# A change to a kernel

A Trainium2 kernel in Tile for eight cores. Each change is traced through the code before it is run; then its result is given, and at the end why.

## The inputs

From the reference program:

~~~python
D_MODEL = 1024
BATCH = 1
SEQ = 512
DEPTH = 2
CHUNK = 64
N_META = 16
BLOCK_Q = 128
N_PAD = BLOCK_Q - N_META
N_MIXERS = 2
D_FF = 2816
RMS_EPS = 1e-6
NEG_INF = -1e30
DA_HEADS = 8
DA_HEAD_DIM = D_MODEL // DA_HEADS // 2
DA_V_DIM = 2 * DA_HEAD_DIM
DA_QK_WIDTH = DA_HEADS * 2 * DA_HEAD_DIM
DA_IN_WIDTH = 2 * DA_QK_WIDTH + DA_HEADS * DA_V_DIM
GLA_HEADS = 4
GLA_KEY_WIDTH = D_MODEL // 2
GLA_VAL_WIDTH = D_MODEL
GLA_DK = GLA_KEY_WIDTH // GLA_HEADS
GLA_DV = GLA_VAL_WIDTH // GLA_HEADS
GLA_GATE_RANK = 16
GLA_GATE_NORM = 16.0
GLA_IN_WIDTH = 2 * GLA_KEY_WIDTH + 2 * GLA_VAL_WIDTH + GLA_GATE_RANK
N_A = (DEPTH + 1) // 2
N_B = DEPTH // 2
kernel_name = "hybrid_diffattn_gla_macaron"
_drawn_inputs = setup_float32
def setup_float32(seed: int = 0) -> dict:
    key = jax.random.key(0)
    ks = jax.random.split(key, 24)
    nrm = lambda k, shape, fan_in: jax.random.normal(k, shape, jnp.float32) * fan_in ** -0.5
    gain = lambda k, shape: 1.0 + 0.02 * jax.random.normal(k, shape, jnp.float32)
    return {
        "x": jax.random.normal(ks[0], (BATCH, SEQ, D_MODEL), jnp.float32),
        "meta": jax.random.normal(ks[1], (N_META, D_MODEL), jnp.float32),
        "ffn1_norm": gain(ks[2], (DEPTH, D_MODEL)),
        "ffn1_w_in": nrm(ks[3], (DEPTH, D_MODEL, 2 * D_FF), D_MODEL),
        "ffn1_w_out": nrm(ks[4], (DEPTH, D_FF, D_MODEL), D_FF),
        "mix_norm": gain(ks[5], (DEPTH, D_MODEL)),
        "ffn2_norm": gain(ks[6], (DEPTH, D_MODEL)),
        "ffn2_w_in": nrm(ks[7], (DEPTH, D_MODEL, 2 * D_FF), D_MODEL),
        "ffn2_w_out": nrm(ks[8], (DEPTH, D_FF, D_MODEL), D_FF),
        "da_w_in": nrm(ks[9], (N_A, D_MODEL, DA_IN_WIDTH), D_MODEL),
        "da_lambda": 0.1 * jax.random.normal(ks[10], (N_A, 4, DA_HEAD_DIM), jnp.float32),
        "da_subln": gain(ks[11], (N_A, DA_V_DIM)),
        "da_w_out": nrm(ks[12], (N_A, DA_HEADS * DA_V_DIM, D_MODEL), DA_HEADS * DA_V_DIM),
        "gla_w_in": nrm(ks[13], (N_B, D_MODEL, GLA_IN_WIDTH), D_MODEL),
        "gla_w_gate2": nrm(ks[14], (N_B, GLA_GATE_RANK, GLA_KEY_WIDTH), GLA_GATE_RANK),
        "gla_b_gate2": 0.1 * jax.random.normal(ks[15], (N_B, GLA_KEY_WIDTH), jnp.float32),
        "gla_norm": gain(ks[16], (N_B, GLA_DV)),
        "gla_w_out": nrm(ks[17], (N_B, GLA_VAL_WIDTH, D_MODEL), GLA_VAL_WIDTH),
        "final_norm": gain(ks[18], (D_MODEL,)),
    }
def setup_float32(seed=0):
    import zlib
    import numpy as np
    out = dict(_drawn_inputs(seed))
    spreads = {}
    factors = {'ffn1_norm': 3.421,
     'ffn2_norm': 5.683,
     'da_subln': 3.152,
     'gla_b_gate2': 2.676,
     'gla_norm': 6.579,
     'final_norm': 2.907}
    for name, (base, spread) in spreads.items():
        noise = np.random.default_rng([zlib.crc32(name.encode()), seed]).standard_normal(out[name].shape)
        drawn = base * np.exp(spread * noise) if base else spread * noise
        out[name] = __import__('jax').numpy.asarray(drawn.astype(out[name].dtype))
    for name, factor in factors.items():
        out[name] = (out[name] * factor).astype(out[name].dtype)
    return out
def setup_inputs():
    return {k: jnp.asarray(v).astype(jnp.bfloat16) for k, v in setup_float32(0).items()}
~~~

## The kernel

This version passes the check below. Parts that the changes do not touch are left out, as marked.

~~~python
from concourse import mybir
import concourse.bass as bass
from concourse.masks import make_identity
BF = mybir.dt.bfloat16
F32 = mybir.dt.float32
ACT = mybir.ActivationFunctionType
ALU = mybir.AluOpType
AX = mybir.AxisListType
ENG = mybir.EngineType
GROUPS = [list(range(8))]
CORES = ("core_a", "core_b", "hbm")
EPS = 1e-6
D, NT, FF, HC = 1024, 8, 2816, 352
PIECES = [(0, 128, 2), (128, 128, 0), (256, 128, 0), (384, 128, 0)]
LAM_INIT = 0.2
def input_shard_spec():
    return {
        "ffn1_w_out": (None, CORES, None),
        "ffn2_w_out": (None, CORES, None),
        "da_w_out": (None, CORES, None),
        "gla_w_out": (None, CORES, None),
        "gla_w_gate2": (None, None, ("core_a", "core_b")),
        "gla_b_gate2": (None, ("core_a", "core_b")),
    }
class Kernel:
    def __init__(self, tc, ins, outs):
        self.tc, self.nc, self.ins, self.out = tc, tc.nc, ins, outs[0]
    def bank(self, cols=512, dt=F32):
        return self.ps.tile([128, cols], dt, name="bk", tag="bk")
    def constants_first(self):
        nc, c = self.nc, self.cp
        self.ident = c.tile([128, 128], BF, name="ident")
        make_identity(nc, self.ident[:])
        self.mhalf = c.tile([128, 1], F32, name="mhalf")
        nc.vector.memset(self.mhalf[:], -0.5)
        self.ones = c.tile([128, 128], BF, name="ones")
        nc.vector.memset(self.ones[:], 1.0)
    def constants(self):
        nc, c = self.nc, self.cp
        self.suf = c.tile([128, 128], BF, name="suf")
# ... lines 41 to 46 left out
        for nm, v in (("epsD", D * EPS), ("epsA", 128 * EPS), ("epsG", 256 * EPS)):
            t = c.tile([128, 1], F32, name=nm)
            nc.gpsimd.memset(t[:], v)
            setattr(self, nm, t)
        self.ind = c.tile([128, 2], BF, name="ind")
# ... lines 52 to 54 left out
        self.mq = c.tile([128, 128], BF, name="mq")
        nc.gpsimd.memset(self.mq[:], 0.0)
        self.mk = c.tile([128, 64], BF, name="mk")
# ... lines 58 to 61 left out
    def gains_first(self):
        nc, c = self.nc, self.cp
        self.grow1 = c.tile([16, 128], BF, name="grow1")
        nc.scalar.dma_start(out=self.grow1[:], in_=self.ins["ffn1_norm"].rearrange("l (k p) -> (l k) p", p=128))
        self.g = c.tile([128, 64], F32, name="gains")
        self.gi = {}
        for i, nm in enumerate(("ffn1_norm", "mix_norm", "ffn2_norm")):
            for l in range(2):
                self.gi[nm, l] = 16 * i + 8 * l
        self.gi["final", 0] = 48
    def gains_first_apply(self):
        nc = self.nc
        gp = self.bank(128, BF)
        nc.tensor.transpose(gp[:, 0:16], self.grow1[:], self.ident[0:16, 0:16])
        nc.vector.tensor_scalar(out=self.g[:, 0:16], in0=gp[:, 0:16], scalar1=32.0, scalar2=None, op0=ALU.mult)
    def gains(self):
        nc, c, ins = self.nc, self.cp, self.ins
        pid = self.pid
        self.grow2 = rows = c.tile([48, 128], BF, name="grow2")
        nc.vector.memset(rows[:], 0.0)
        view = lambda a: a.rearrange("l (k p) -> (l k) p", p=128)
        nc.sync.dma_start(out=rows[0:16, :], in_=view(ins["mix_norm"]))
        nc.sync.dma_start(out=rows[16:32, :], in_=view(ins["ffn2_norm"]))
        nc.sync.dma_start(out=rows[32:40, :], in_=ins["final_norm"].rearrange("(k p) -> k p", p=128))
        nc.sync.dma_start(out=rows[40:41, :], in_=ins["da_subln"][0:1, :])
        gview = ins["gla_norm"][0:1, :]
        nc.sync.dma_start(out=rows[41:42, :], in_=gview[:, bass.ds((pid % 2) * 128, 128)])
        self.lp = c.tile([128, 4, 64], BF, name="lp")
        nc.sync.dma_start(out=self.lp[:], in_=ins["da_lambda"][0].partition_broadcast(128))
    def gains_apply(self):
        nc = self.nc
        gp = self.bank(128, BF)
        nc.tensor.transpose(gp[:, 0:48], self.grow2[:], self.ident[0:48, 0:48])
        for dst, a, b, v in (
            (16, 0, 40, 32.0),
            (56, 40, 41, (1.0 - LAM_INIT) * 128.0**0.5),
            (57, 41, 42, 16.0),
        ):
            nc.vector.tensor_scalar(out=self.g[:, dst : dst + b - a], in0=gp[:, a:b], scalar1=v, scalar2=None, op0=ALU.mult)
        self.g_sub, self.g_gla = self.g[:, 56:57], self.g[:, 57:58]
    def lam(self):
        nc, c, lp = self.nc, self.cp, self.lp
        pr = c.tile([128, 2, 64], F32, name="lpr")
        nc.vector.tensor_tensor(out=pr[:], in0=lp[:, 0::2, :], in1=lp[:, 1::2, :], op=ALU.mult)
        s = c.tile([128, 2], F32, name="lsum")
        nc.vector.tensor_reduce(out=s[:], in_=pr[:], axis=AX.X, op=ALU.add)
        e = c.tile([128, 2], F32, name="lexp")
        nc.scalar.activation(e[:], s[:], ACT.Exp)
        self.lamt = c.tile([128, 1], F32, name="lamt")
        nc.vector.tensor_tensor(out=self.lamt[:], in0=e[:, 0:1], in1=e[:, 1:2], op=ALU.subtract)
        nc.vector.tensor_scalar(out=self.lamt[:], in0=self.lamt[:], scalar1=LAM_INIT, scalar2=None, op0=ALU.add)
        self.lamc = c.tile([32, 1], F32, name="lamc")
        nc.vector.tensor_scalar(out=self.lamc[:], in0=self.lamt[0:32, :], scalar1=-1.0, scalar2=None, op0=ALU.mult)
        nc.vector.memset(self.lamc[0:16, :], 1.0)
    def weights(self):
        w, ins, pid = self.wp, self.ins, self.pid
        self.wi, self.wo, self.loads = {}, {}, []
        add = lambda dst, src: self.loads.append((dst, src))
        def ffn(nm, l):
            wi = w.tile([128, 8, 2, HC], BF, name=f"{nm}wi{l}")
            src = ins[nm + "_w_in"][l].rearrange("(k p) (t h) -> p k t h", p=128, t=2)
            for t in range(2):
                for kk in (0, 4):
                    add(wi[:, kk : kk + 4, t, :], src[:, kk : kk + 4, t, bass.ds(pid * HC, HC)])
            wo = w.tile([128, 3, D], BF, name=f"{nm}wo{l}")
            so = ins[nm + "_w_out"][l]
            add(wo[:, 0:2, :], so[0:256, :].rearrange("(k p) d -> p k d", p=128))
            add(wo[0:96, 2, :], so[256:352, :])
            self.wi[nm, l], self.wo[nm, l] = wi, wo
        ffn("ffn1", 0)
        self.daw = w.tile([128, 8, 3, 128], BF, name="daw")
        src = ins["da_w_in"][0].rearrange("(k p) (t h) -> p k t h", p=128, t=3)
        for t in range(3):
            add(self.daw[:, :, t, :], src[:, :, t, bass.ds(pid * 128, 128)])
        self.dawo = w.tile([128, D], BF, name="dawo")
# ... lines 137 to 139 left out
        self.gw = gw = w.tile([128, 8, 640 + 16], BF, name="glaw")
        src = ins["gla_w_in"][0].rearrange("(k p) h -> p k h", p=128)
        head, own, oth = pid // 2, pid, pid + 1 - (pid % 2) * 2
        for at, n, frm in (
            (0, 128, 2048 + own * 128),
            (128, 128, head * 128),
            (256, 128, 512 + head * 128),
            (384, 128, 1024 + own * 128),
            (512, 128, 1024 + oth * 128),
# ... lines 149 to 151 left out
        self.gwo = w.tile([128, D], BF, name="glawo")
        add(self.gwo[:], ins["gla_w_out"][0])
        self.wg = w.tile([17, 128], BF, name="wg2")
        add(self.wg[0:16, :], ins["gla_w_gate2"][0])
        add(self.wg[16:17, :], ins["gla_b_gate2"][0:1, :])
        ffn("ffn2", 1)
    def load(self, n, gate=True):
        nc = self.nc
        for dst, src in self.loads[:n]:
            if gate and dst.shape[0] > 1:
                at = dst
                while len(at.shape) > 2:
                    at = at[:, 0]
                nc.vector.memset(at[:, 0:1], 0.0)
            nc.sync.dma_start(out=dst, in_=src)
        del self.loads[:n]
    def load_x(self, p, eng):
        x0, nx, m = PIECES[p]
        t = self.io.tile([128, D], BF, name=f"xt{p}", tag=f"xt{p}", offset=2048 * p)
        eng.dma_start(out=t[:], in_=self.ins["x"][0, x0 : x0 + nx, :])
        self.xt.append(t)
        if p == 0:
            self.xm = self.io.tile([16, D], BF, name="xm", tag="xm", offset=8192)
            eng.dma_start(out=self.xm[:], in_=self.ins["meta"][:, :])
    def load_own(self):
        nc = self.nc
        self.xin = []
        for i, (x0, nx, m) in enumerate(PIECES):
            w = nx // 8
            t = self.io.tile([m + w, D], BF, name=f"xin{i}", tag=f"xin{i}", offset=10240 + 2048 * i)
            if m:
                nc.sync.dma_start(out=t[0:m, :], in_=self.ins["meta"][bass.ds(self.pid * m, m), :])
            nc.sync.dma_start(out=t[m : m + w, :], in_=self.ins["x"][0, bass.ds(self.pid * w + x0, w), :])
            self.xin.append(t)
    def start(self, p):
        nc = self.nc
        x0, nx, m = PIECES[p]
        n = self.w[p]
        gi = self.gi["ffn1_norm", 0]
        hn = self.hp.tile([128, 8, 8, n], BF, name="hn", tag=f"hn{p}")
        parts = [(self.xt[p], 128, m, 16)] + ([(self.xm, 16, 0, m)] if m else [])
        todo = []
        for i, (xt, rows, at, cnt) in enumerate(parts):
            xs = self.io.tile([128, D], BF, name="xs", tag=f"xs{i}{p % 2}", offset=18432 + 2048 * (2 if i else p % 2))
            v = self.sp.tile([128, 2], F32, name="xv", tag=f"xv{i}")
            nc.scalar.activation(xs[0:rows, :], xt[0:rows, :], ACT.Square, accum_out=v[0:rows, 0:1])
            nc.vector.tensor_scalar(out=v[0:rows, 0:1], in0=v[0:rows, 0:1], scalar1=D * EPS, scalar2=None, op0=ALU.add)
            nc.gpsimd.tensor_tensor(out=v[0:rows, 1:2], in0=v[0:rows, 0:1], in1=self.mhalf[0:rows, 0:1], op=ALU.pow)
            nc.vector.tensor_scalar(out=xs[0:rows, :], in0=xt[0:rows, :], scalar1=v[0:rows, 1:2], scalar2=None, op0=ALU.mult)
            todo.append((xs, rows, at, cnt))
        yield
        for xs, rows, at, cnt in todo:
            pt = self.bank(1024, BF)
            for k in range(8):
                nc.tensor.transpose(pt[:, k * rows : (k + 1) * rows], xs[0:rows, k * 128 : (k + 1) * 128], self.ident[0:rows, 0:rows])
            ptv = pt[:, 0 : 8 * rows].rearrange("p (k r f) -> p r k f", k=8, r=8)
            gb = self.g[:, gi : gi + 4].unsqueeze(1).unsqueeze(3).broadcast_to([128, 8, 4, cnt])
            nc.vector.tensor_tensor(out=hn[:, :, 0:4, at : at + cnt], in0=ptv[:, :, 0:4, :], in1=gb, op=ALU.mult)
            for k in range(4, 8):
                nc.scalar.activation(hn[:, :, k, at : at + cnt], ptv[:, :, k, :], ACT.Copy, scale=self.g[:, gi + k : gi + k + 1])
        self.hn[p] = hn
    def own(self, p):
        nc = self.nc
        n = self.w[p]
        pt = self.bank(8 * n, BF)
        for k in range(8):
            nc.tensor.transpose(pt[:, k * n : (k + 1) * n], self.xin[p][:, k * 128 : (k + 1) * 128], self.ident[0:n, 0:n])
        nc.vector.tensor_copy(self.h[p][:], pt[:, 0 : 8 * n].rearrange("p (k n) -> p k n", k=8))
    def rsqrt(self, x, out, t, eps_tile, eps):
# ... lines 221 to 226 left out
        v = self.sp.tile([128, t.shape[-1]], F32, name="nv", tag="nv")
        u = self.sp.tile([128, t.shape[-1]], F32, name="nu", tag="nu")
# ... lines 229 to 232 left out
        for i in range(2):
            nc.vector.scalar_tensor_tensor(out=u[:], in0=t, scalar=-0.5, in1=t, op0=ALU.mult, op1=ALU.mult)
            nc.vector.tensor_tensor(out=u[:], in0=u[:], in1=v[:], op=ALU.mult)
            nc.vector.scalar_tensor_tensor(out=out if i else t, in0=u[:], scalar=1.5, in1=t, op0=ALU.add, op1=ALU.mult)
    def gather(self, p, hs):
        tc, n = self.tc, self.w[p]
        every = self.hp.tile([128, 8, 8, n], BF, name="hn", tag=f"hn{p}")
        with tc.collective(replica_groups=GROUPS, shared_outs=[every[:]], sems=1, stream="ag") as cc:
            (s,) = cc.sems
            inc = cc.remote_dma_broadcast_einops(every[:], hs[:], remote_sem=s, repeat="R p k f -> S p R k f")
            cc.wait_inc(s, inc, acquire=[every[:]])
        self.hn[p] = every
    def reduce(self, p, y):
        tc, n = self.tc, self.w[p]
        d = self.hp.tile([128, 8, n], BF, name="d", tag=f"d{p}")
        with tc.collective(replica_groups=GROUPS, shared_outs=[d[:]], shared_ins=[y[:]], sems=1, stream="rs") as cc:
            (s,) = cc.sems
            inc = cc.remote_dma_broadcast_einops(d[:], y[:], remote_sem=s, reduce="R p S k f -> S p k f", op=ALU.add)
            cc.wait_inc(s, inc, acquire=[d[:]], acquire_for_writing=[y[:]])
        return d
    def post(self, p, y, coef, gi, last):
        nc, n = self.nc, self.w[p]
        d = self.reduce(p, y)
        yield 4.3
        h = self.h[p]
        nc.vector.scalar_tensor_tensor(out=h[:], in0=d[:], scalar=coef, in1=h[:], op0=ALU.mult, op1=ALU.add)
        sq = self.sp.tile([128, 8, n], BF, name="sq", tag="sq")
        nc.scalar.activation(sq[:], h[:], ACT.Square)
        hg = self.sp.tile([128, 8, n], F32, name="hg", tag="hg")
        g = self.g[:, gi : gi + 8].unsqueeze(2).broadcast_to([128, 8, n])
        nc.vector.tensor_tensor(out=hg[:], in0=h[:], in1=g, op=ALU.mult)
        yield 0.9
        pm = self.pn.tile([128, 512], F32, name="nm", tag="nm")
        for k in range(8):
            nc.tensor.matmul(pm[:, 0:n], lhsT=self.ones[:], rhs=sq[:, k, :], start=k == 0, stop=k == 7)
        rs = self.sp.tile([128, n], F32, name="rs", tag="rs")
        t = self.sp.tile([128, n], F32, name="rt", tag="rt")
        self.rsqrt(pm[:, 0:n], rs[:], t[:], self.epsD[:], D * EPS)
        hs = self.sp.tile([128, 8, n], BF, name="hs", tag=f"hs{p}")
        nc.vector.tensor_tensor(out=hs[:], in0=hg[:], in1=rs[:].unsqueeze(1).broadcast_to([128, 8, n]), op=ALU.mult)
        if last:
            yield 2.2
            self.emit_out(p, hs)
        else:
            self.gather(p, hs)
    def emit_out(self, p, hs):
        nc, tc = self.nc, self.tc
        x0, nx, m = PIECES[p]
        w = nx // 8
        pt = self.bank(1024, BF)
        for k in range(8):
            nc.tensor.transpose(pt[0:w, k * 128 : (k + 1) * 128], hs[:, k, m : m + w], self.ident[:])
        o = self.sp.tile([w, D], BF, name="o", tag="o")
        nc.vector.tensor_copy(o[:, 0:512], pt[0:w, 0:512])
        nc.scalar.copy(o[:, 512:1024], pt[0:w, 512:1024])
        every = self.io.tile([w, 8, D], BF, name="oe", tag=f"oe{p % 2}", offset=16384 * (p % 2))
        with tc.collective(replica_groups=GROUPS, shared_outs=[every[:]], sems=1, stream="ag") as cc:
            (s,) = cc.sems
            inc = cc.remote_dma_broadcast_einops(every[:], o[:], remote_sem=s, repeat="R p f -> S p R f")
            cc.wait_inc(s, inc, acquire=[every[:]])
        nc.sync.dma_start(out=self.out[0, x0 : x0 + nx, :].rearrange("(r p) d -> p r d", r=8), in_=every[:])
    def tick(self, us):
        self.now += us
        while self.queue and self.queue[0][0] <= self.now:
            self.step(self.queue.pop(0))
    def step(self, item):
        due, seq, p, g = item
        d = next(g, None)
        if d is not None:
            self.queue.append((max(due, self.now) + d, seq, p, g))
            self.queue.sort(key=lambda i: i[:2])
    def drain(self, p=None):
        while any(p is None or i[2] == p for i in self.queue):
            item = self.queue.pop(0)
            self.now = max(self.now, item[0])
            self.step(item)
    def push(self, p, g):
        self.seq += 1
        self.step((self.now, self.seq, p, g))
    def proj(self, p, w, M=128, bank=None, at=0):
        nc, N = self.nc, 8 * self.w[p]
        b = self.bank() if bank is None else bank
        for k in range(8):
            nc.tensor.matmul(b[0:M, at : at + N], lhsT=w(k), rhs=self.hn[p][:, :, k, :], start=k == 0, stop=k == 7, skip_group_check=True)
        return b
    def out_proj(self, p, y, parts):
        nc, N, n = self.nc, 8 * self.w[p], self.w[p]
        per = 512 // N
        groups = [list(range(m, min(m + per, 8))) for m in range(0, 8, per)]
        banks = [self.bank() for _ in groups]
        for ms, b in zip(groups, banks):
            for j, m in enumerate(ms):
                for i, (w, r) in enumerate(parts[:-1]):
                    nc.tensor.matmul(b[:, j * N : j * N + N], lhsT=w(m), rhs=r, start=i == 0 and j == 0, stop=False, skip_group_check=True)
        for q, (ms, b) in enumerate(zip(groups, banks)):
            for j, m in enumerate(ms):
                w, r = parts[-1]
                nc.tensor.matmul(
                    b[:, j * N : j * N + N], lhsT=w(m), rhs=r, start=len(parts) == 1 and j == 0, stop=True, skip_group_check=True
                )
            src = b[:, 0 : len(ms) * N].rearrange("p (j s f) -> p s j f", j=len(ms), s=8)
            dst = y[:, :, ms[0] : ms[0] + len(ms), :]
            if q % 2:
                nc.scalar.copy(dst, src)
            else:
                nc.vector.tensor_copy(dst, src)
    def ffn(self, nm, l, p, y):
        nc, N = self.nc, 8 * self.w[p]
        wi, wo = self.wi[nm, l], self.wo[nm, l]
        acts = []
        for i, M in enumerate((128, 128, 96)):
            b = self.proj(p, lambda k: wi[:, k, 0, i * 128 : i * 128 + M], M)
            self.proj(p, lambda k: wi[:, k, 1, i * 128 : i * 128 + M], M, b, N)
            sg = self.sp.tile([128, N], BF, name="sg", tag="sg")
            nc.scalar.activation(sg[0:M, :], b[0:M, 0:N], ACT.Silu)
            a = self.sp.tile([128, N], BF, name="a", tag=f"act{i}")
            nc.vector.tensor_tensor(out=a[0:M, :], in0=sg[0:M, :], in1=b[0:M, N : 2 * N], op=ALU.mult)
            acts.append(a)
            self.tick(N * 16 * 0.515e-3)
        parts = [
            ((lambda m, i=i, M=M: wo[0:M, i, m * 128 : (m + 1) * 128]), acts[i][0:M, :])
            for i, M in enumerate((128, 128, 96))
        ]
        self.out_proj(p, y, parts)
        self.now += N * 24 * 0.515e-3
    def split(self, p, b, xdst, mdst, scale=None):
        nc = self.nc
        x0, nx, m = PIECES[p]
        n = self.w[p]
        P = xdst.shape[0]
        src = b[0:P, :].rearrange("p (r f) -> p r f", r=8)
        s = 1.0 if scale is None else scale
        nc.scalar.activation(xdst.rearrange("p (r f) -> p r f", r=8), src[:, :, m:n], ACT.Copy, scale=s)
        if m:
            nc.vector.tensor_scalar(
                out=mdst.rearrange("p (r f) -> p r f", r=8), in0=src[:, :, 0:m], scalar1=s, scalar2=None, op0=ALU.mult
            )
    def tokens(self, p):
        x0, nx, m = PIECES[p]
        res = [(0, 16)] if m else []
        return res + [(1 + x0 // 128 + j, 128) for j in range(nx // 128)]
    def da_setup(self):
        nc, c = self.nc, self.cp
        self.qx = c.tile([128, 512], BF, name="qx")
        self.kx = c.tile([128, 512], BF, name="kx")
        self.qm = c.tile([128, 32], BF, name="qm")
        nc.gpsimd.memset(self.qm[:], 0.0)
        self.km = c.tile([128, 16], BF, name="km")
        self.v = c.tile([128, 5, 128], BF, name="vv")
        self.vx = c.tile([128, 512], BF, name="vx")
        self.vm = c.tile([128, 128], BF, name="vm")
        nc.gpsimd.memset(self.vm[:], 0.0)
        self.pm = c.tile([32, 128], BF, name="pmeta")
        nc.gpsimd.memset(self.pm[:], 0.0)
        self.ab = []
        for b in range(1, 5):
            t = c.tile([128, b * 128 + 128], BF, name=f"ab{b}")
            nc.gpsimd.memset(t[:, b * 128 :], 0.0)
            self.ab.append(t)
    def da(self, p, y):
        nc = self.nc
        x0, nx, m = PIECES[p]
        N, n = 8 * self.w[p], self.w[p]
        W = self.daw
        xs = slice(x0, x0 + nx)
        b = p + 1
        nk = 128 * b
        tot = nk + 16
        qk = self.proj(p, lambda k: W[:, k, 0, :])
        self.proj(p, lambda k: W[:, k, 1, :], bank=qk, at=N)
        vp = self.proj(p, lambda k: W[:, k, 2, :])
        if m:
            qv = qk[:, 0:N].rearrange("p (r f) -> p r f", r=8)
            nc.scalar.activation(self.qx[:, xs].rearrange("p (r f) -> p r f", r=8), qv[:, :, m:n], ACT.Copy, scale=0.125)
            for mp in range(2):
                h = slice(64 * mp, 64 * mp + 64)
                nc.vector.tensor_scalar(
                    out=self.qm[h, 16 * mp : 16 * mp + 16].rearrange("p (r f) -> p r f", r=8), in0=qv[h, :, 0:m], scalar1=0.125, scalar2=None, op0=ALU.mult
                )
        else:
            nc.scalar.activation(self.qx[:, xs], qk[:, 0:N], ACT.Copy, scale=0.125)
        self.split(p, qk[:, N : 2 * N], self.kx[:, xs], self.km[:])
        self.split(p, vp[:, 0:N], self.vx[:, xs], self.vm[:, 0:16])
        yield 1.8
        segs = [(0, tot)] if tot <= 512 else [(0, 512), (512, 16)]
        nseg = len(segs)
        banks = [[self.bank() for _ in segs] for _ in range(2)]
        nm = self.sp.tile([128, 2, 2], F32, name="nmx", tag="nmx")
        ls = self.sp.tile([128, 2, 2], F32, name="ls", tag="ls")
        for mp in range(2):
# ... lines 423 to 431 left out
        for mp in range(2):
# ... lines 433 to 436 left out
        pts = [self.sp.tile([128, 528], BF, name="pt", tag=f"pt{mp}") for mp in range(2)]
        for mp in range(2):
# ... lines 439 to 442 left out
        if m:
            mb = self.bank()
            nc.tensor.matmul(mb[0:32, 0:16], lhsT=self.qm[:], rhs=self.km[:], start=True, stop=True, skip_group_check=True)
            mx = self.sp.tile([32, 4], F32, name="mmx", tag="mmx")
# ... lines 447 to 450 left out
        lr = self.sp.tile([128, 2], F32, name="lrs", tag="lrs")
# ... lines 452 to 479 left out
        aT = self.sp.tile([128, 640], BF, name="aT", tag="aT")
# ... lines 481 to 498 left out
        sq = self.sp.tile([128, N], BF, name="osq", tag="osq0")
        nc.scalar.activation(sq[:], o[:, 0:N], ACT.Square)
        yield 0.4
        on = self.headnorm(p, [sq[:]], o, self.g_sub, self.epsA[:])
# ... lines 503 to 505 left out
    def headnorm(self, p, sqs, o, gain, eps_tile):
        nc = self.nc
        x0, nx, m = PIECES[p]
        N, n = 8 * self.w[p], self.w[p]
# ... lines 510 to 512 left out
        t = self.sp.tile([128, N], F32, name="ort", tag="ort")
        rs = self.sp.tile([128, N], F32, name="ors", tag="ors")
        self.rsqrt(sm[:, 0:N], rs[:], t[:], eps_tile, None)
        on = self.sp.tile([128, N], BF, name="on", tag="on")
# ... lines 517 to 523 left out
    def gla_setup(self):
        nc, c = self.nc, self.cp
        self.glr = c.tile([17, 528], BF, name="glr")
        nc.gpsimd.memset(self.glr[:], 1.0)
        self.gq = c.tile([128, 528], BF, name="gq")
        self.kvx = c.tile([128, 3, 512], BF, name="kvx")
        self.kvm = c.tile([128, 3, 128], BF, name="kvm")
        nc.gpsimd.memset(self.kvm[:], 0.0)
    def gla(self, p, y):
        nc = self.nc
        x0, nx, m = PIECES[p]
        N, n = 8 * self.w[p], self.w[p]
        W = self.gw
        xs = slice(16 + x0, 16 + x0 + nx)
# ... lines 538 to 541 left out
        kb_ = self.proj(p, lambda k: W[:, k, 256:384])
        def keep(b, i, at):
            v = b[:, at : at + N].rearrange("p (r f) -> p r f", r=8)
            nc.vector.tensor_copy(self.kvx[:, i, x0 : x0 + nx].rearrange("p (r f) -> p r f", r=8), v[:, :, m:n])
            if m:
                nc.vector.tensor_copy(self.kvm[:, i, 0:16].rearrange("p (r f) -> p r f", r=8), v[:, :, 0:m])
# ... lines 548 to 559 left out
        ls = self.sp.tile([128, 2, 128], BF, name="lsg", tag="lsg")
        az = self.sp.tile([128, 2, 128], F32, name="az", tag="az")
# ... lines 562 to 576 left out
        og = self.sp.tile([128, N], F32, name="og", tag="og")
# ... lines 578 to 580 left out
        for i, (t, rows) in enumerate(toks):
# ... lines 582 to 585 left out
            vv = self.sp.tile([128, 256], BF, name="gv", tag="gv")
# ... lines 587 to 593 left out
            eg = self.sp.tile([128, 128], F32, name="eg", tag="eg")
            nc.scalar.activation(eg[0:rows, :], gs[0:rows, 0:128], ACT.Exp)
            dc = self.sp.tile([128, 2], F32, name="dc", tag="dc")
            nc.scalar.activation(dc[:, 0 : len(chunks)], gs[:, 128 : 128 + len(chunks)], ACT.Exp)
            kd = self.sp.tile([128, 128], BF, name="kd", tag="kd")
# ... lines 599 to 602 left out
        sl = self.sp.tile([128, N], F32, name="sl", tag="sl")
# ... lines 604 to 607 left out
        todo = []
        for i, (t, rows) in enumerate(toks):
# ... lines 610 to 616 left out
            for ci, (r0, rn) in enumerate(chunks):
                src = kvps[ci][:, 0:256]
                S = self.sp.tile([128, 256], F32, name="S", tag=f"S{len(todo) % 2}")
# ... lines 620 to 626 left out
                Sb = self.sp.tile([128, 256], BF, name="Sb", tag=f"Sb{len(todo)}")
                nc.scalar.copy(Sb[:], S[:])
                todo.append((Sb, 16 + (t - 1) * 128 + r0, r0, rn) if t else (Sb, 0, nx, rn))
        sil = self.sp.tile([128, N], F32, name="sil", tag="sil")
# ... lines 631 to 639 left out
        sq = self.sp.tile([128, 2 * N], BF, name="osq", tag="osq")
        nc.scalar.activation(sq[:], oo[:, 0 : 2 * N], ACT.Square)
        yield 0.3
        on = self.headnorm(p, [sq[:, 0:N], sq[:, N : 2 * N]], oo, self.g_gla, self.epsG[:])
# ... lines 644 to 647 left out
    def run(self):
        tc, nc = self.tc, self.nc
        self.w = [m + nx // 8 for _, nx, m in PIECES]
        np_ = len(PIECES)
        self.now, self.seq, self.queue, self.lnexp = 0.0, 0, [], False
        with (
            tc.sbuf_pool(name="const", bufs=1) as self.cp,
            tc.sbuf_pool(name="weights", bufs=1) as self.wp,
            tc.sbuf_pool(name="io", bufs=1) as self.io,
            tc.sbuf_pool(name="work", bufs=2) as self.sp,
            tc.sbuf_pool(name="xch", bufs=1) as self.hp,
            tc.psum_pool(name="ps", bufs=7) as self.ps,
            tc.psum_pool(name="pn", bufs=1) as self.pn,
        ):
            with tc.manual_schedule(engines={ENG.PE, ENG.Activation, ENG.DVE, ENG.Pool, ENG.SP}):
                self.xt = []
                self.load_x(0, nc.scalar)
                self.pid = nc.sync.partition_id()
                self.gains_first()
                self.weights()
                self.load(4, False)
                nc.scalar.preload_act_table(ACT.Silu)
                self.load_x(1, nc.sync)
                self.load(2, False)
                self.load_x(2, nc.sync)
                self.load_x(3, nc.sync)
                self.load_own()
                self.constants_first()
                self.h = [self.cp.tile([128, 8, n], F32, name=f"h{i}") for i, n in enumerate(self.w)]
                self.hn = [None] * np_
                self.gains()
                starts = [self.start(p) for p in range(np_)]
                next(starts[0])
                self.gains_first_apply()
                next(starts[0], None)
                self.constants()
                next(starts[1])
                self.da_setup()
                self.gla_setup()
                stages = [
                    (("ffn1", 0), 0.5, self.gi["mix_norm", 0]),
                    ("da", 1.0, self.gi["ffn2_norm", 0]),
                    (("ffn2", 0), 0.5, self.gi["ffn1_norm", 1]),
                    (("ffn1", 1), 0.5, self.gi["mix_norm", 1]),
                    ("gla", 1.0, self.gi["ffn2_norm", 1]),
                    (("ffn2", 1), 0.5, self.gi["final", 0]),
                ]
                for si, (fn, coef, gi) in enumerate(stages):
                    last = si == len(stages) - 1
                    if isinstance(fn, tuple):
                        self.lnexp = False
                        for p in range(np_):
                            self.drain(p)
                            y = self.hp.tile([128, 8, 8, self.w[p]], BF, name="y", tag=f"y{p}")
                            self.ffn(fn[0], fn[1], p, y)
                            if si == 0:
                                if p + 1 < np_:
                                    next(starts[p + 1], None)
                                if p + 2 < np_:
                                    next(starts[p + 2])
                                self.own(p)
                                if p == 0:
                                    self.gains_apply()
                            self.push(p, self.post(p, y, coef, gi, last))
                            self.load(2)
                            self.tick(0)
                    else:
                        self.lnexp = True
                        nc.scalar.preload_act_table_set("natural_log_exp_and_others")
                        if fn == "da":
                            self.lam()
                        ys = [self.hp.tile([128, 8, 8, self.w[p]], BF, name="y", tag=f"y{p}") for p in range(np_)]
                        gens = [getattr(self, fn)(p, ys[p]) for p in range(np_)]
                        order = {
                            "da": "00 01 10 02 11 03 20 04 12 21 13 05 30 14 22 15 31 23 24 32 25 33 34 35",
                            "gla": "00 01 02 03 10 04 11 05 12 06 13 07 20 14 21 15 22 16 23 17 30 24 31 25 32 26 33 27 34 35 36 37",
                        }[fn]
                        lastph = 5 if fn == "da" else 7
                        for o in order.split():
                            p, ph = int(o[0]), int(o[1])
                            if ph == 0:
                                self.drain(p)
                            us = next(gens[p])
                            if ph == lastph:
                                self.push(p, self.post(p, ys[p], coef, gi, last))
                                self.load(2)
                            self.tick(us)
                self.drain()
def kernel(tc, ins, outs):
    Kernel(tc, ins, outs).run()
~~~

## The check

Each version is built for the chip and then run in the instruction-level simulator with its race detector on. The run must end, and the outputs must be finite and agree with the reference within bounds. A version can fail by a data race, a semaphore race, a deadlock, NaN or inf, wrong values, a read of memory that it has not written, or a refusal by the build. The simulator fills memory that was never written with NaN and refuses most reads of bytes that still belong to an earlier tile. Tile gives a tile its slot at its first write; tiles of one tag take their slots in the order in which the code first writes them, while other ready work may be reordered; a deadlock over slots is found when the kernel is built.

## Change 1, to the kernel above

~~~diff
--- before.py
+++ after.py
@@ -99,14 +99,16 @@
         ):
             nc.vector.tensor_scalar(out=self.g[:, dst : dst + b - a], in0=gp[:, a:b], scalar1=v, scalar2=None, op0=ALU.mult)
         self.g_sub, self.g_gla = self.g[:, 56:57], self.g[:, 57:58]
-    def lam(self):
+    def lam_sums(self):
         nc, c, lp = self.nc, self.cp, self.lp
         pr = c.tile([128, 2, 64], F32, name="lpr")
         nc.vector.tensor_tensor(out=pr[:], in0=lp[:, 0::2, :], in1=lp[:, 1::2, :], op=ALU.mult)
-        s = c.tile([128, 2], F32, name="lsum")
-        nc.vector.tensor_reduce(out=s[:], in_=pr[:], axis=AX.X, op=ALU.add)
+        self.lsum = c.tile([128, 2], F32, name="lsum")
+        nc.vector.tensor_reduce(out=self.lsum[:], in_=pr[:], axis=AX.X, op=ALU.add)
+    def lam(self):
+        nc, c = self.nc, self.cp
         e = c.tile([128, 2], F32, name="lexp")
-        nc.scalar.activation(e[:], s[:], ACT.Exp)
+        nc.scalar.activation(e[:], self.lsum[:], ACT.Exp)
         self.lamt = c.tile([128, 1], F32, name="lamt")
         nc.vector.tensor_tensor(out=self.lamt[:], in0=e[:, 0:1], in1=e[:, 1:2], op=ALU.subtract)
         nc.vector.tensor_scalar(out=self.lamt[:], in0=self.lamt[:], scalar1=LAM_INIT, scalar2=None, op0=ALU.add)
@@ -120,12 +122,14 @@
         def ffn(nm, l):
             wi = w.tile([128, 8, 2, HC], BF, name=f"{nm}wi{l}")
             src = ins[nm + "_w_in"][l].rearrange("(k p) (t h) -> p k t h", p=128, t=2)
+            n = 4 if nm == "ffn1" and l == 0 else 2
             for t in range(2):
-                for kk in (0, 4):
-                    add(wi[:, kk : kk + 4, t, :], src[:, kk : kk + 4, t, bass.ds(pid * HC, HC)])
+                for kk in range(0, 8, n):
+                    add(wi[:, kk : kk + n, t, :], src[:, kk : kk + n, t, bass.ds(pid * HC, HC)])
             wo = w.tile([128, 3, D], BF, name=f"{nm}wo{l}")
             so = ins[nm + "_w_out"][l]
-            add(wo[:, 0:2, :], so[0:256, :].rearrange("(k p) d -> p k d", p=128))
+            add(wo[:, 0, :], so[0:128, :])
+            add(wo[:, 1, :], so[128:256, :])
             add(wo[0:96, 2, :], so[256:352, :])
             self.wi[nm, l], self.wo[nm, l] = wi, wo
         ffn("ffn1", 0)
@@ -173,16 +177,15 @@
         if p == 0:
             self.xm = self.io.tile([16, D], BF, name="xm", tag="xm", offset=8192)
             eng.dma_start(out=self.xm[:], in_=self.ins["meta"][:, :])
-    def load_own(self):
-        nc = self.nc
-        self.xin = []
-        for i, (x0, nx, m) in enumerate(PIECES):
-            w = nx // 8
-            t = self.io.tile([m + w, D], BF, name=f"xin{i}", tag=f"xin{i}", offset=10240 + 2048 * i)
-            if m:
-                nc.sync.dma_start(out=t[0:m, :], in_=self.ins["meta"][bass.ds(self.pid * m, m), :])
-            nc.sync.dma_start(out=t[m : m + w, :], in_=self.ins["x"][0, bass.ds(self.pid * w + x0, w), :])
-            self.xin.append(t)
+    def load_own(self, i):
+        nc = self.nc
+        x0, nx, m = PIECES[i]
+        w = nx // 8
+        t = self.io.tile([m + w, D], BF, name=f"xin{i}", tag=f"xin{i}", offset=10240 + 2048 * i)
+        if m:
+            nc.sync.dma_start(out=t[0:m, :], in_=self.ins["meta"][bass.ds(self.pid * m, m), :])
+        nc.sync.dma_start(out=t[m : m + w, :], in_=self.ins["x"][0, bass.ds(self.pid * w + x0, w), :])
+        self.xin.append(t)
     def start(self, p):
         nc = self.nc
         x0, nx, m = PIECES[p]
@@ -200,15 +203,19 @@
             nc.vector.tensor_scalar(out=xs[0:rows, :], in0=xt[0:rows, :], scalar1=v[0:rows, 1:2], scalar2=None, op0=ALU.mult)
             todo.append((xs, rows, at, cnt))
         yield
-        for xs, rows, at, cnt in todo:
-            pt = self.bank(1024, BF)
-            for k in range(8):
-                nc.tensor.transpose(pt[:, k * rows : (k + 1) * rows], xs[0:rows, k * 128 : (k + 1) * 128], self.ident[0:rows, 0:rows])
-            ptv = pt[:, 0 : 8 * rows].rearrange("p (k r f) -> p r k f", k=8, r=8)
-            gb = self.g[:, gi : gi + 4].unsqueeze(1).unsqueeze(3).broadcast_to([128, 8, 4, cnt])
-            nc.vector.tensor_tensor(out=hn[:, :, 0:4, at : at + cnt], in0=ptv[:, :, 0:4, :], in1=gb, op=ALU.mult)
-            for k in range(4, 8):
-                nc.scalar.activation(hn[:, :, k, at : at + cnt], ptv[:, :, k, :], ACT.Copy, scale=self.g[:, gi + k : gi + k + 1])
+        for i, (xs, rows, at, cnt) in enumerate(todo):
+            for k0 in (0, 4) if i == 0 else (0,):
+                nk = 4 if i == 0 else 8
+                pt = self.bank(1024, BF)
+                for k in range(nk):
+                    nc.tensor.transpose(pt[:, k * rows : (k + 1) * rows], xs[0:rows, (k0 + k) * 128 : (k0 + k + 1) * 128], self.ident[0:rows, 0:rows])
+                ptv = pt[:, 0 : nk * rows].rearrange("p (k r f) -> p r k f", k=nk, r=8)
+                if k0 == 0:
+                    gb = self.g[:, gi : gi + nk].unsqueeze(1).unsqueeze(3).broadcast_to([128, 8, nk, cnt])
+                    nc.vector.tensor_tensor(out=hn[:, :, 0:nk, at : at + cnt], in0=ptv, in1=gb, op=ALU.mult)
+                else:
+                    for k in range(nk):
+                        nc.scalar.activation(hn[:, :, k0 + k, at : at + cnt], ptv[:, :, k, :], ACT.Copy, scale=self.g[:, gi + k0 + k : gi + k0 + k + 1])
         self.hn[p] = hn
     def own(self, p):
         nc = self.nc
@@ -237,7 +244,7 @@
     def gather(self, p, hs):
         tc, n = self.tc, self.w[p]
         every = self.hp.tile([128, 8, 8, n], BF, name="hn", tag=f"hn{p}")
-        with tc.collective(replica_groups=GROUPS, shared_outs=[every[:]], sems=1, stream="ag") as cc:
+        with tc.collective(replica_groups=GROUPS, shared_outs=[every[:]], sems=1, stream=f"ag{p % 2}") as cc:
             (s,) = cc.sems
             inc = cc.remote_dma_broadcast_einops(every[:], hs[:], remote_sem=s, repeat="R p k f -> S p R k f")
             cc.wait_inc(s, inc, acquire=[every[:]])
@@ -245,7 +252,7 @@
     def reduce(self, p, y):
         tc, n = self.tc, self.w[p]
         d = self.hp.tile([128, 8, n], BF, name="d", tag=f"d{p}")
-        with tc.collective(replica_groups=GROUPS, shared_outs=[d[:]], shared_ins=[y[:]], sems=1, stream="rs") as cc:
+        with tc.collective(replica_groups=GROUPS, shared_outs=[d[:]], shared_ins=[y[:]], sems=1, stream=f"rs{p % 2}") as cc:
             (s,) = cc.sems
             inc = cc.remote_dma_broadcast_einops(d[:], y[:], remote_sem=s, reduce="R p S k f -> S p k f", op=ALU.add)
             cc.wait_inc(s, inc, acquire=[d[:]], acquire_for_writing=[y[:]])
@@ -253,7 +260,7 @@
     def post(self, p, y, coef, gi, last):
         nc, n = self.nc, self.w[p]
         d = self.reduce(p, y)
-        yield 4.3
+        yield "B"
         h = self.h[p]
         nc.vector.scalar_tensor_tensor(out=h[:], in0=d[:], scalar=coef, in1=h[:], op0=ALU.mult, op1=ALU.add)
         sq = self.sp.tile([128, 8, n], BF, name="sq", tag="sq")
@@ -261,7 +268,7 @@
         hg = self.sp.tile([128, 8, n], F32, name="hg", tag="hg")
         g = self.g[:, gi : gi + 8].unsqueeze(2).broadcast_to([128, 8, n])
         nc.vector.tensor_tensor(out=hg[:], in0=h[:], in1=g, op=ALU.mult)
-        yield 0.9
+        yield "C"
         pm = self.pn.tile([128, 512], F32, name="nm", tag="nm")
         for k in range(8):
             nc.tensor.matmul(pm[:, 0:n], lhsT=self.ones[:], rhs=sq[:, k, :], start=k == 0, stop=k == 7)
@@ -271,7 +278,7 @@
         hs = self.sp.tile([128, 8, n], BF, name="hs", tag=f"hs{p}")
         nc.vector.tensor_tensor(out=hs[:], in0=hg[:], in1=rs[:].unsqueeze(1).broadcast_to([128, 8, n]), op=ALU.mult)
         if last:
-            yield 2.2
+            yield "O"
             self.emit_out(p, hs)
         else:
             self.gather(p, hs)
@@ -286,29 +293,22 @@
         nc.vector.tensor_copy(o[:, 0:512], pt[0:w, 0:512])
         nc.scalar.copy(o[:, 512:1024], pt[0:w, 512:1024])
         every = self.io.tile([w, 8, D], BF, name="oe", tag=f"oe{p % 2}", offset=16384 * (p % 2))
-        with tc.collective(replica_groups=GROUPS, shared_outs=[every[:]], sems=1, stream="ag") as cc:
+        with tc.collective(replica_groups=GROUPS, shared_outs=[every[:]], sems=1, stream=f"ag{p % 2}") as cc:
             (s,) = cc.sems
             inc = cc.remote_dma_broadcast_einops(every[:], o[:], remote_sem=s, repeat="R p f -> S p R f")
             cc.wait_inc(s, inc, acquire=[every[:]])
         nc.sync.dma_start(out=self.out[0, x0 : x0 + nx, :].rearrange("(r p) d -> p r d", r=8), in_=every[:])
-    def tick(self, us):
-        self.now += us
-        while self.queue and self.queue[0][0] <= self.now:
-            self.step(self.queue.pop(0))
-    def step(self, item):
-        due, seq, p, g = item
-        d = next(g, None)
-        if d is not None:
-            self.queue.append((max(due, self.now) + d, seq, p, g))
-            self.queue.sort(key=lambda i: i[:2])
+    def push(self, p, g):
+        self.queue.append([p, g, next(g)])
+    def adv(self, phase=None):
+        if self.queue and phase in (None, self.queue[0][2]):
+            item = self.queue[0]
+            item[2] = next(item[1], None)
+            if item[2] is None:
+                self.queue.pop(0)
     def drain(self, p=None):
-        while any(p is None or i[2] == p for i in self.queue):
-            item = self.queue.pop(0)
-            self.now = max(self.now, item[0])
-            self.step(item)
-    def push(self, p, g):
-        self.seq += 1
-        self.step((self.now, self.seq, p, g))
+        while any(p is None or i[0] == p for i in self.queue):
+            self.adv()
     def proj(self, p, w, M=128, bank=None, at=0):
         nc, N = self.nc, 8 * self.w[p]
         b = self.bank() if bank is None else bank
@@ -336,7 +336,7 @@
                 nc.scalar.copy(dst, src)
             else:
                 nc.vector.tensor_copy(dst, src)
-    def ffn(self, nm, l, p, y):
+    def ffn(self, nm, l, p, y, hook):
         nc, N = self.nc, 8 * self.w[p]
         wi, wo = self.wi[nm, l], self.wo[nm, l]
         acts = []
@@ -348,13 +348,12 @@
             a = self.sp.tile([128, N], BF, name="a", tag=f"act{i}")
             nc.vector.tensor_tensor(out=a[0:M, :], in0=sg[0:M, :], in1=b[0:M, N : 2 * N], op=ALU.mult)
             acts.append(a)
-            self.tick(N * 16 * 0.515e-3)
+            hook(i)
         parts = [
             ((lambda m, i=i, M=M: wo[0:M, i, m * 128 : (m + 1) * 128]), acts[i][0:M, :])
             for i, M in enumerate((128, 128, 96))
         ]
         self.out_proj(p, y, parts)
-        self.now += N * 24 * 0.515e-3
     def split(self, p, b, xdst, mdst, scale=None):
         nc = self.nc
         x0, nx, m = PIECES[p]
@@ -398,21 +397,23 @@
         b = p + 1
         nk = 128 * b
         tot = nk + 16
-        qk = self.proj(p, lambda k: W[:, k, 0, :])
-        self.proj(p, lambda k: W[:, k, 1, :], bank=qk, at=N)
+        q = self.proj(p, lambda k: W[:, k, 0, :])
+        kk = self.proj(p, lambda k: W[:, k, 1, :])
         vp = self.proj(p, lambda k: W[:, k, 2, :])
+        slots = lambda t, lo, hi: t.rearrange("p (r f) -> p r f", r=8)[:, :, lo:hi]
+        natural = lambda t: t.rearrange("p (r f) -> p r f", r=8)
+        qv = q[:, 0:N]
+        nc.vector.tensor_scalar(out=natural(self.qx[:, xs]), in0=slots(qv, m, n), scalar1=0.125, scalar2=None, op0=ALU.mult)
         if m:
-            qv = qk[:, 0:N].rearrange("p (r f) -> p r f", r=8)
-            nc.scalar.activation(self.qx[:, xs].rearrange("p (r f) -> p r f", r=8), qv[:, :, m:n], ACT.Copy, scale=0.125)
             for mp in range(2):
                 h = slice(64 * mp, 64 * mp + 64)
                 nc.vector.tensor_scalar(
-                    out=self.qm[h, 16 * mp : 16 * mp + 16].rearrange("p (r f) -> p r f", r=8), in0=qv[h, :, 0:m], scalar1=0.125, scalar2=None, op0=ALU.mult
+                    out=natural(self.qm[h, 16 * mp : 16 * mp + 16]), in0=slots(qv[h, :], 0, m), scalar1=0.125, scalar2=None, op0=ALU.mult
                 )
-        else:
-            nc.scalar.activation(self.qx[:, xs], qk[:, 0:N], ACT.Copy, scale=0.125)
-        self.split(p, qk[:, N : 2 * N], self.kx[:, xs], self.km[:])
-        self.split(p, vp[:, 0:N], self.vx[:, xs], self.vm[:, 0:16])
+        for src, x_, m_ in ((kk, self.kx, self.km[:]), (vp, self.vx, self.vm[:, 0:16])):
+            nc.scalar.copy(natural(x_[:, xs]), slots(src[:, 0:N], m, n))
+            if m:
+                nc.scalar.copy(natural(m_), slots(src[:, 0:N], 0, m))
         yield 1.8
         segs = [(0, tot)] if tot <= 512 else [(0, 512), (512, 16)]
         nseg = len(segs)
@@ -649,7 +650,7 @@
         tc, nc = self.tc, self.nc
         self.w = [m + nx // 8 for _, nx, m in PIECES]
         np_ = len(PIECES)
-        self.now, self.seq, self.queue, self.lnexp = 0.0, 0, [], False
+        self.queue, self.lnexp = [], False
         with (
             tc.sbuf_pool(name="const", bufs=1) as self.cp,
             tc.sbuf_pool(name="weights", bufs=1) as self.wp,
@@ -660,7 +661,7 @@
             tc.psum_pool(name="pn", bufs=1) as self.pn,
         ):
             with tc.manual_schedule(engines={ENG.PE, ENG.Activation, ENG.DVE, ENG.Pool, ENG.SP}):
-                self.xt = []
+                self.xt, self.xin = [], []
                 self.load_x(0, nc.scalar)
                 self.pid = nc.sync.partition_id()
                 self.gains_first()
@@ -668,14 +669,17 @@
                 self.load(4, False)
                 nc.scalar.preload_act_table(ACT.Silu)
                 self.load_x(1, nc.sync)
-                self.load(2, False)
+                self.load(3, False)
+                self.load_own(0)
                 self.load_x(2, nc.sync)
-                self.load_x(3, nc.sync)
-                self.load_own()
                 self.constants_first()
                 self.h = [self.cp.tile([128, 8, n], F32, name=f"h{i}") for i, n in enumerate(self.w)]
                 self.hn = [None] * np_
                 self.gains()
+                self.load_x(3, nc.sync)
+                for p in range(1, np_):
+                    self.load_own(p)
+                self.load(4, False)
                 starts = [self.start(p) for p in range(np_)]
                 next(starts[0])
                 self.gains_first_apply()
@@ -692,46 +696,68 @@
                     ("gla", 1.0, self.gi["ffn2_norm", 1]),
                     (("ffn2", 1), 0.5, self.gi["final", 0]),
                 ]
+                orders = {
+                    "da": "00 C 01 10 02 B 03 04 C 11 05 12 20 13 14 21 15 B 22 30 C 23 24 31 25 B 32 C 33 34 35",
+                    "gla": "00 C 01 02 03 B 10 04 11 05 C 06 12 07 13 20 14 21 15 16 22 17 B 23 C 30 24 31 25 26 32 27 B 33 C 34 35 36 37",
+                }
                 for si, (fn, coef, gi) in enumerate(stages):
                     last = si == len(stages) - 1
+                    ys = [self.hp.tile([128, 8, 8, self.w[p]], BF, name="y", tag=f"y{p}") for p in range(np_)]
+                    post = lambda p: self.push(p, self.post(p, ys[p], coef, gi, last))
                     if isinstance(fn, tuple):
                         self.lnexp = False
+                        mixer_next = not last and not isinstance(stages[si + 1][0], tuple)
+                        after_mixer = si > 0 and not isinstance(stages[si - 1][0], tuple)
                         for p in range(np_):
                             self.drain(p)
-                            y = self.hp.tile([128, 8, 8, self.w[p]], BF, name="y", tag=f"y{p}")
-                            self.ffn(fn[0], fn[1], p, y)
-                            if si == 0:
-                                if p + 1 < np_:
+                            def hook(i):
+                                if si == 0 and i == 0 and p > 0:
+                                    self.own(p - 1)
+                                if si == 0 and i == 1 and p + 1 < np_:
                                     next(starts[p + 1], None)
-                                if p + 2 < np_:
-                                    next(starts[p + 2])
+                                if si == 0 and i == 2 and p == 0:
+                                    self.gains_apply()
+                                if si == 0 and i == 2 and p == 1:
+                                    self.lam_sums()
+                                if after_mixer and p < 2:
+                                    if i < 2:
+                                        self.adv("BC"[i])
+                                elif i == 0:
+                                    self.adv("C")
+                                elif i == 2:
+                                    self.adv("O")
+                                if si or p:
+                                    self.load(1)
+                                if i == 2 and mixer_next and p == np_ - 1:
+                                    nc.scalar.preload_act_table_set("natural_log_exp_and_others")
+                            self.ffn(fn[0], fn[1], p, ys[p], hook)
+                            if si == 0 and p + 2 < np_:
+                                next(starts[p + 2])
+                            if si == 0 and p == np_ - 1:
                                 self.own(p)
-                                if p == 0:
-                                    self.gains_apply()
-                            self.push(p, self.post(p, y, coef, gi, last))
-                            self.load(2)
-                            self.tick(0)
+                            if not (after_mixer and p == 0):
+                                self.adv("B")
+                            post(p)
                     else:
                         self.lnexp = True
-                        nc.scalar.preload_act_table_set("natural_log_exp_and_others")
-                        if fn == "da":
-                            self.lam()
-                        ys = [self.hp.tile([128, 8, 8, self.w[p]], BF, name="y", tag=f"y{p}") for p in range(np_)]
                         gens = [getattr(self, fn)(p, ys[p]) for p in range(np_)]
-                        order = {
-                            "da": "00 01 10 02 11 03 20 04 12 21 13 05 30 14 22 15 31 23 24 32 25 33 34 35",
-                            "gla": "00 01 02 03 10 04 11 05 12 06 13 07 20 14 21 15 22 16 23 17 30 24 31 25 32 26 33 27 34 35 36 37",
-                        }[fn]
                         lastph = 5 if fn == "da" else 7
-                        for o in order.split():
+                        for o in orders[fn].split():
+                            if o in "BC":
+                                self.adv(o)
+                                continue
                             p, ph = int(o[0]), int(o[1])
                             if ph == 0:
                                 self.drain(p)
-                            us = next(gens[p])
+                            next(gens[p])
+                            if o == "00" and fn == "da":
+                                self.lam()
+                            if ph == lastph - 1 and p == np_ - 1:
+                                nc.scalar.preload_act_table(ACT.Silu)
                             if ph == lastph:
-                                self.push(p, self.post(p, ys[p], coef, gi, last))
-                                self.load(2)
-                            self.tick(us)
+                                post(p)
+                            if ph in (1, 3):
+                                self.load(1)
                 self.drain()
 def kernel(tc, ins, outs):
     Kernel(tc, ins, outs).run()
~~~

### Trace

1. Hunks in order.
- `lam` splits into `lam_sums` (tiles `lpr`, `lsum`) and `lam` (`lexp`, `lamt`, `lamc`).
- `weights`: later FFN input loads go in pieces of two k-blocks, and `wo[:, 0:2, :]` becomes two loads.
- `load_own(i)` loads one piece.
- `start` transposes four k-blocks per bank for the 128-row part and eight for the meta part (tag `bk`).
- `gather`, `reduce` and `emit_out` use streams `ag0`/`ag1` and `rs0`/`rs1`.
- `post` yields letters. `tick`/`step` go; `push` and `drain` are rewritten, and `adv` is new.
- `ffn` takes a `hook`.
- `da` puts q, k and v in three banks and evacuates them with other engines.
- `run` has new load places, orders, hooks and table preloads.

2. Lambda. Does `lam` read a sum before it is written? `lp` is loaded by `gains()` before the stages. `self.lam_sums()` is called in stage 0 at p=1, i=2. `self.lam()` runs after "00" of the mixer. Phase 0 of `da` is fully printed up to `yield 1.8` and names neither `lamt` nor `lamc`, so both are written before any later phase. Closed.

3. Weight pieces. For n=2, `range(0, 8, 2)` gives 0, 2, 4, 6, so t=0 and t=1 cover all eight blocks. `wo[:, 0, :]`, `wo[:, 1, :]` and `wo[0:96, 2, :]` take rows 0:128, 128:256 and 256:352, the same bytes as before. The gate in `load` reduces [128, 2, 352] to [128, 352] through `at[:, 0]`, while a two-dimensional `wo` slice passes straight through.

4. Do the loads come before their readers? `ffn1` layer 0 has 4+3=7 loads, and `load(4)` plus `load(3)` issue all seven. `load(4, False)` then takes the three `daw` pieces and the next entry. Lines 137 to 139 are left out. `dawo` is declared just before them and `gw` just after, so the middle FFN loads belong there; their count is not visible. If they are `dawo`, `ffn2` 0 and `ffn1` 1, there are two groups of 4·2+3=11. Stage 0 issues 3·3=9 (`if si or p`). The mixer issues one at phases 1 and 3 of each piece, 8 more, making 17 before `ffn2` 0 needs 11. That stage adds 12 (29 against 22), and `ffn1` 1 adds 12 (41). The gla weights then need roughly 22+6+1+2=31. gla adds 8 (49), against 42 for the final FFN. The margin is positive at every point of this count.

5. `load_own`. `self.pid` is set before its first use, and `self.xin` starts empty. Pieces 0, then 1, 2, 3 are appended in order, so `self.xin[p]` indexes correctly. `own(p)` is called at p=1, 2, 3 hook 0 for pieces 0, 1, 2, and after `ffn` for piece 3. All `xin` DMAs precede these calls.

6. `start` indices. For i=0, rows=128, k0=4: transposes read columns 512 to 1023 of `xs` and write `pt[:, 0:512]`. `ptv` is [128, 8, 4, 16], and the copies write `hn[:, :, 4..7, at:at+16]` with gain `gi + 4 + k`. For k0=0 the multiply fills blocks 0..3. For the meta part, rows=16, nk=8: `pt[:, 0:128]` becomes [128, 8, 8, 2], and `gb` is [128, 8, 8, 2]. All blocks of `hn` are written. Each VectorE instruction has one PSUM input, legal by the Trainium skill's PSUM page.
The transposes write contiguous even-length bf16 runs, so the paired-slot warning of that page does not bite.

7. `xs` slots. The tag `xs0{p%2}` is shared by pieces 0 and 2. `next(starts[2])` comes after `ffn` for p=0, while the second half of `starts[0]` ran before the stages. Piece 3 begins after `ffn(1)`; piece 1 was transposed in hook 1 of p=0. The readers of each old tile precede its successor.

8. Queue, stage 0. p=0 ends with [0 B]. p=1: hook 0 runs `own(0)`, then `adv("B")` makes 0 C, and 1 is pushed. Is `h[0]` written before phase B? Yes, by `own(0)` in that hook. Are the mix gains? `gains_apply` ran at p=0, i=2. p=2: hook 0 runs `own(1)` and C ends 0 with its gather; B moves 1 to C. p=3 ends with [2 C][3 B].

9. The da order. "C" finishes 2, "B" and "C" take 3 through, before 20 and 30. "05" pushes 0 and "15" pushes 1; "B","C" finish 0; after 25, "B","C" finish 1. The end is [2 B][3 B]. Each piece's digits run 0..5 once. Stage 2: p=0 hooks 0 and 1 run B and C on piece 2, p=1 does so on piece 3. Then `adv("B")` takes 0 to C. So `hn[2]` and `hn[3]` are regathered before `ffn` reads them, and `drain(p)` would force it otherwise. Stage 3 begins with [2 C][3 B] and closes likewise.

10. gla and last stage. "C", "B", "C" finish 2 and 3 before 20 and 30; all eight digits of each piece occur once in order. In the last stage 0 goes B to C after p=1, C to O at hook 0 of p=2, and emits at hook 2. The final `drain()` empties the rest.

11. Shared tags of `post`. `sq` and `hg` have bufs=2. Only the head moves, so at most one item sits between B and C. `nm` lives inside C. `y{p}` tiles are named at stage start, but every earlier `y{p}` reduce was emitted by its `push` before the stage ended.

12. Does the third bank in `da` exhaust seven slots? q, kk and vp are all read before `yield 1.8`, so phase 0 leaves none live. The tightest printed neighbourhood is 31, 25, 32: four score banks, two of `out_proj`, then whatever 32 opens. Some of those lines are left out. "01 10 02" has two or three banks plus three. The new orders interleave pieces less than the old ones, so live spans mostly shorten. No printed bank waits on a later reader.

13. `da` evacuation. `slots(qv, m, n)` for piece 0 is [128, 8, 16] from stride 18, and `natural(self.qx[:, xs])` is [128, 8, 16]. `qm` writes use partitions 0:64 and 64:128 with matching inputs. `kk` and `vp` are copied to `kx`, `vx`, `km`, and `vm[:, 0:16]`. Names and shapes agree. VectorE and ScalarE read different banks, so the collision rule of the PSUM page is not touched.

14. Tables. The ln/exp set is preloaded at hook 2 of p=3, after the last Silu; what follows there on ScalarE is copies and Square. Silu is preloaded after 34 or 36. Headnorm follows the printed `yield 0.4` or `yield 0.3`; whether it ends by then lies partly in left-out lines.

15. Streams. Two reduces may now be in flight, on `rs0` and `rs1`, with distinct `d{p}` and `y{p}`. Each collective takes its own `cc.sems` and waits with `acquire`. All cores trace one order. The Trainium skill does not say how streams behave.

16. Weighing: no printed line yields a fault. The riskiest new access is the regathered `hn[p]` under the new queue, closed by `self.drain(p)` before each reader. Remaining doubt rests on streams and on hidden banks in the mixers. The forecast is a pass.

Verdict before the run: it passes the check (chance of passing: 80 in 100).

### Result

The version passed the check.

## Why change 1 passed

A near version read memory that it had not written, or went out of bounds:

~~~text
concourse.bass_interp.WorkerFailure: Worker process crashed during simulation: 1 (exit code 1), 2 (exit code 1), 4 (exit code 1), 6 (exit code 1), 7 (exit code 1), 8 (exit code 1)
Worker 1 raised RuntimeError: Attempt to read data for sbuf tensor h0_163 (id: 29) accessed memory that's uninitialized
(The other workers' errors are in this exception's `raised`, and on stderr.)
~~~

From that version to this one:

~~~diff
--- before.py
+++ after.py
@@ -736,7 +736,7 @@
                             if si == 0 and p == np_ - 1:
                                 self.own(p)
-                            post(p)
                             if not (after_mixer and p == 0):
                                 self.adv("B")
+                            post(p)
                     else:
                         self.lnexp = True
~~~

The riskiest place is the first read of `self.h[p]` in stage 0. Phase "B" of `post` reads it (`in1=h[:]`), and its first write is `own(p)`. The change moves `own(0)` from after `ffn` for p=0 into hook 0 of p=1, so "B" of piece 0 must not run earlier.

What keeps it right is `self.adv("B")` standing before `post(p)`. At p=0 the queue is empty, so `adv` does nothing, and `post(0)` leaves [0 B]. At p=1, hook 0 runs `own(0)` first; the later `adv("B")` then reads a written tile. Pieces 1 and 2 follow the same pattern. `own(3)` runs before piece 3 is queued.

In the near version `post(p)` came first. At p=0 the queue already held [0 B], so `adv("B")` issued the read of `h[0]` before `own(0)`. The message names `h0_163` as uninitialized, which fits tile `h0`; that the reader is the `scalar_tensor_tensor` in `post` is likely, since the message names no instruction.

The original kernel called `self.own(p)` before `self.push`. The rule, that a tile's first write must be issued before its read, comes from the stated check and the message.

On a chip. No chip run of this version is shown, and a pass in the simulator leaves that open.

The trace in hindsight. Step 8 decided it: it asked whether `h[0]` is written before phase B, and answered with `own(0)` in hook 0 of p=1 and a queue of [0 B] after p=0. It did not say outright that this rests on `adv("B")` preceding `post(p)`. Step 16 named the regathered `hn[p]` as riskiest instead of `h[p]`.

The middle load count in step 4, the bank count in step 12 and the table order in step 14 rested partly on left-out lines; step 15 left the stream behaviour open. The pass shows that none of these caused a fault in the simulator's run; it does not give the hidden counts.

To carry over. When a tile's first write is deferred to a later hook, walk the phase queue for the first trip, including whether advancing comes before or after pushing, and check that the write is issued before the phase that reads it.
